# A change to a kernel

A Trainium2 kernel in Tile. Each change is traced through the code before it is run; then its result is given, and at the end why.

## The inputs

From the reference program:

~~~python
D_MODEL = 1024
BATCH = 1
SEQ = 1024
DEPTH = 1
CHUNK = 128
GM_GROUPS = 8
GM_WIDTH = 512
GM_GROUP_DIM = GM_WIDTH // GM_GROUPS
N_HEADS = 8
N_KV_HEADS = 2
HEAD_DIM = 64
Q_PER_KV = N_HEADS // N_KV_HEADS
Q_WIDTH = N_HEADS * HEAD_DIM
KV_WIDTH = N_KV_HEADS * HEAD_DIM
WINDOW = 128
BLOCK = 128
N_BRANCH = 2
D_FF = ((-(-8 * D_MODEL // 3) + 255) // 256) * 256
IN_WIDTH = 2 * GM_WIDTH + Q_WIDTH + 2 * KV_WIDTH + N_BRANCH * D_MODEL
N_MOD = 6
EPS = 1e-6
NEG_INF = -1e30
kernel_name = "hybrid_gmlp_swa_alibi_adaln_encoder"
_drawn_inputs = setup_inputs
def setup_inputs(seed: int = 0) -> dict:
    key = jax.random.key(seed)
    ks = jax.random.split(key, 20)
    f32 = jnp.float32
    def nrm(k, shape, scale):
        return jax.random.normal(k, shape, f32) * scale
    def gain(k, shape):
        return 1.0 + 0.02 * jax.random.normal(k, shape, f32)
    L, D = DEPTH, D_MODEL
    return {
        "x": nrm(ks[0], (BATCH, SEQ, D), 1.0),
        "c": nrm(ks[1], (BATCH, D), 1.0),
        "w_ada": nrm(ks[2], (L, D, N_MOD * D), 0.5 * D ** -0.5),
        "b_ada": nrm(ks[3], (L, N_MOD * D), 0.02),
        "norm1_g": gain(ks[4], (L, D)),
        "w_in": nrm(ks[5], (L, D, IN_WIDTH), D ** -0.5),
        "gm_v_g": gain(ks[6], (L, GM_WIDTH)),
        "gm_w_s": nrm(ks[7], (L, GM_GROUPS, CHUNK, CHUNK), CHUNK ** -0.5),
        "gm_b_s": gain(ks[8], (L, GM_GROUPS, CHUNK)),
        "q_norm_g": gain(ks[9], (L, HEAD_DIM)),
        "k_norm_g": gain(ks[10], (L, HEAD_DIM)),
        "attn_sink": nrm(ks[11], (L, N_HEADS), 0.5),
        "w_a": nrm(ks[12], (L, GM_WIDTH, D), GM_WIDTH ** -0.5),
        "w_b": nrm(ks[13], (L, Q_WIDTH, D), Q_WIDTH ** -0.5),
        "w_o": nrm(ks[14], (L, D, D), D ** -0.5),
        "norm2_g": gain(ks[15], (L, D)),
        "w_ffn_in": nrm(ks[16], (L, D, 2 * D_FF), D ** -0.5),
        "w_ffn_out": nrm(ks[17], (L, D_FF, D), D_FF ** -0.5),
    }
def setup_inputs(seed=0):
    import zlib
    import numpy as np
    out = dict(_drawn_inputs(seed))
    spreads = {}
    factors = {'b_ada': 2.792,
     'norm1_g': 8.0,
     'gm_v_g': 8.0,
     'gm_b_s': 8.0,
     'q_norm_g': 8.0,
     'k_norm_g': 8.0,
     'attn_sink': 8.0,
     'norm2_g': 8.0}
    for name, (base, spread) in spreads.items():
        noise = np.random.default_rng([zlib.crc32(name.encode()), seed]).standard_normal(out[name].shape)
        drawn = base * np.exp(spread * noise) if base else spread * noise
        out[name] = __import__('jax').numpy.asarray(drawn.astype(out[name].dtype))
    for name, factor in factors.items():
        out[name] = (out[name] * factor).astype(out[name].dtype)
    return out
~~~

## The kernel

This version passes the check below. Parts that the changes do not touch are left out, as marked.

~~~python
from contextlib import ExitStack
import concourse.bass as bass
import concourse.tile as tile
from concourse import mybir
from concourse.masks import make_identity
from concourse._compat import with_exitstack
F32 = mybir.dt.float32
F32R = mybir.dt.float32r
BF16 = mybir.dt.bfloat16
AF = mybir.ActivationFunctionType
ALU = mybir.AluOpType
AX = mybir.AxisListType
PSUM = bass.MemoryType.PSUM
P = 128
D = 1024
S = 1024
KT = D // P
HALF = 512
NT = HALF // P
NB = S // P
GW = 512
GROUPS = 8
HD = 64
NH = 8
NKV = 2
QPK = NH // NKV
DFF = 2816
NF = DFF // P
EPS = 1e-6
NEG = -1e30
UNIT = 1024
FA, FB, FC = 2, 1, 4
PLAIN_GATES = 2
ZEROS = (9, 1)
BIAS = 4
# ... lines 36 to 59 left out
):
# ... lines 61 to 63 left out
        def __init__(self, eng):
            self.eng = eng
        def __getattr__(self, name):
            f = getattr(self.eng, name)
            def call(*args, **kw):
                ins = f(*args, **kw)
                if in_order[0]:
                    tc.keep_in_program_order(ins)
                return ins
            return call
    V, A, G, T = (Engine(e) for e in (nc.vector, nc.scalar, nc.gpsimd, nc.tensor))
    pool = lambda name, bufs=1, **kw: tc.tile_pool(name=name, bufs=bufs, **kw)
    const = ctx.enter_context(pool("const"))
    wpool = ctx.enter_context(pool("wpool", 3))
    hpool = ctx.enter_context(pool("hpool", 4))
    mid = ctx.enter_context(pool("mid", 8))
    t2 = ctx.enter_context(pool("t2", 4))
    small = ctx.enter_context(pool("small", 4))
    dram = ctx.enter_context(tc.tile_pool(name="dram", bufs=1, space=bass.MemoryType.DRAM))
    psum = ctx.enter_context(pool("psum", 4, space=PSUM))
    n_names = [0]
    def nm(s):
        n_names[0] += 1
        return f"{s}_{n_names[0]}"
    def mm_bank():
        return psum.tile([P, 512], F32, tag="mm", name=nm("mm"))
    def at_bank():
        return psum.tile([P, 512], F32, tag="at", name=nm("at"))
    def tmp(dt=F32):
        return t2.tile([P, 512], dt, tag="t2", name=nm("t2"))
    def stream(tag):
        return t2.tile([P, 512], F32, tag=tag, name=nm(tag), bufs=2)
    def midt(dt, shape):
        return mid.tile([P, 2048], dt, tag="mid", name=nm("mid")).rearrange(
            "p (a b) -> p a b", a=shape
        )
    def hid():
        return hpool.tile([P, 2048], F32R, tag="h", name=nm("h")).rearrange(
            "p (a b) -> p a b", a=4
        )
    def sm(n, name):
        return small.tile([P, n], F32, tag=name, name=nm(name))
    def load(dst, src):
        tc.keep_in_program_order(nc.sync.dma_start(dst, src))
    def store(dst, src):
        nc.gpsimd.dma_start(dst, src)
    def ordered_store(dst, src):
        tc.keep_in_program_order(nc.gpsimd.dma_start(dst, src))
    def after(ins, prev):
        if prev is not None:
            tc.add_manual_dep(
                ins.ins, prev.ins.name,
                mybir.DependencyInfo(mybir.DependencyClass.NoSync, mybir.DependencyReason.DATA),
                reason="issue order")
        return ins
    def raw_unit(src):
        r = wpool.tile([P, UNIT], F32, tag="raw", name=nm("raw"))
        load(r, src)
        return r
    def unit(src, eng=None, raw=None):
        r = raw if raw is not None else raw_unit(src)
        h = wpool.tile([P, UNIT], F32R, tag="wh", name=nm("wh"))
        l = wpool.tile([P, UNIT], F32R, tag="wl", name=nm("wl"))
        A.copy(h, r)
        (eng or V).tensor_tensor(l, r, h.bitcast(F32), op=ALU.subtract)
        return h, l
    def mm3(out, a, b, first, last):
        T.matmul(out, a[0], b[0], start=first, stop=False)
        T.matmul(out, a[0], b[1], start=False, stop=False)
        T.matmul(out, a[1], b[0], start=False, stop=last)
    ident = const.tile([P, P], F32, tag="ident", name="ident")
    make_identity(nc, ident)
    crow = wpool.tile([P, UNIT], F32, tag="raw", name="crow")[:, :512]
    ones = const.tile([P, P], F32, tag="ones", name="ones")
    V.memset(ones, 1.0)
    zeros = const.tile([P, P], F32R, tag="zeros", name="zeros")
    V.tensor_scalar(zeros, ones, 0.0, None, op0=ALU.mult)
    V.memset(crow, 0.0)
    identr = const.tile([P, P], F32R, tag="identr", name="identr")
    V.tensor_copy(identr, ident)
    nhalf = const.tile([P, 16], F32, tag="nhalf", name="nhalf")
    V.memset(nhalf, -0.5)
    epsc = const.tile([P, 1], F32, tag="epsc", name="epsc")
    V.memset(epsc, EPS)
    cc = const.tile([P, 104], F32, tag="cc", name="cc")
    bada, g1c, g2c, bsT = cc[:, :48], cc[:, 48:56], cc[:, 56:64], cc[:, 64:72]
    ccol, silu_col = cc[:, 72:80], cc[:, 80:88]
    base = const.tile([P, 48], F32, tag="base", name="base")
    def load_cond():
        load(crow[0:2, :], c.rearrange("(a b) -> a b", a=2))
    def silu_rows():
        pcs = [at_bank() for _ in range(2)]
        for i, pc in enumerate(pcs):
            T.matmul(pc, ident[:, i : i + 1].to_broadcast([P, P]), crow, start=True, stop=True)
        return pcs
    def silu_cond(pcs, i0=0):
        for i, pc in enumerate(pcs, i0):
            A.activation(silu_c[:, i * 512 : (i + 1) * 512], pc, AF.Silu)
    mod = const.tile([P, 48], F32, tag="mod", name="mod")
    acc_mod = const.tile([P, 48], F32, tag="acc_mod", name="acc_mod")
    SH1, SC1, GT1, SH2, SC2, GT2 = (8 * i for i in range(6))
    def ada_base():
        for sc, g in ((SC1, g1c), (SC2, g2c)):
            V.scalar_tensor_tensor(out=base[:, sc : sc + 8], in0=bada[:, sc : sc + 8], scalar=1.0,
                                   in1=g, op0=ALU.add, op1=ALU.mult)
        V.tensor_scalar(base[:, GT1:SH2], bada[:, GT1:SH2], 0.5, None, op0=ALU.mult)
# ... lines 170 to 186 left out
    def ada_pair(k):
        r = midt(F32, 2)
        if k > 3:
            load(r.rearrange("p a b -> p (a b)"), w_ada1[k])
        else:
            for i in range(2):
                load(r[:, i, :], w_ada1[k, :, i * D : (i + 1) * D])
        return r
    x1d = dram.tile([D, S], F32, tag="x1d", name="x1d")
    hd = dram.tile([2, D, HALF], F32, tag="hd", name="hd")
    cd = dram.tile([P, D], F32, tag="cd", name="cd")
    pd = dram.tile([2, KT, 2, P, HALF], F32, tag="pd", name="pd")
    md = dram.tile([2, PLAIN_GATES * P, HALF], F32, tag="md", name="md")
    NP = NF // 2
    wS = dram.tile([NP, P, 4 * HALF], F32, tag="wS", name="wS")
    tA = dram.tile([NP, P, 4 * HALF], F32, tag="tA", name="tA")
    tB = dram.tile([NP, P, 4 * HALF], F32, tag="tB", name="tB")
# ... lines 204 to 206 left out
    silu_c = apool.tile([P, D], F32, tag="silu_c", name="silu_c")
    rows = apool.tile([P, GW + 2 * HD + NH], F32, tag="rows", name="rows")
    vgain, gq, gk = rows[:, :GW], rows[:, GW : GW + HD], rows[:, GW + HD : GW + 2 * HD]
    sinkb = rows[:, GW + 2 * HD :]
    gqk = apool.tile([P, HD], F32, tag="gqk", name="gqk")
    nsink = apool.tile([P, NH], F32, tag="nsink", name="nsink")
    bias = apool.tile([P, NH, 384], BF16, tag="bias", name="bias")
    def attention_constants():
        load(rows, rowv.partition_broadcast(P))
        tc.keep_in_program_order(V.scalar_tensor_tensor(
            out=gqk, in0=gq, scalar=HD ** -0.5, in1=gk, op0=ALU.mult, op1=ALU.mult))
        V.tensor_scalar(nsink, sinkb, -1.0, None, op0=ALU.mult)
    def bias_base():
        d0, d1 = tmp()[:, :384], tmp()[:, :384]
        G.iota(d0, pattern=[[1, 384]], base=-P, channel_multiplier=-1,
               allow_small_or_imprecise_dtypes=True)
        V.tensor_scalar(d1, d0, -1.0, None, op0=ALU.mult)
        V.tensor_tensor(d0, d0, d1, op=ALU.max)
        V.tensor_scalar(d1, d0, float(P), NEG, op0=ALU.is_gt, op1=ALU.mult)
        return d0, d1
    def build_bias(d0, d1, heads):
        for h in heads:
            V.scalar_tensor_tensor(
                out=bias[:, h, :], in0=d0, scalar=-(2.0 ** -(h + 1)), in1=d1, op0=ALU.mult,
                op1=ALU.add,
            )
    kbuf = apool.tile([P, 2, NKV, 5 * P], F32R, tag="kbuf", name="kbuf")
    def open_bank(bank, one, zero):
        T.matmul(bank, zero, one.unsqueeze(1).to_broadcast([P, 4, P]), start=True, stop=False)
    def keep_going(bank, one, zero, n):
        for _ in range(n):
            T.matmul(bank, zero, one.unsqueeze(1).to_broadcast([P, 4, P]), start=False, stop=False)
    def rstd(sums, n, r):
        ms = sm(5, "ms")
        V.tensor_scalar(ms[:, :n], sums, 1.0 / D, EPS, op0=ALU.mult, op1=ALU.add)
        G.tensor_tensor(r[:, :n], ms[:, :n], nhalf[:, :n], op=ALU.pow)
    def col_rstd(ss, n, r):
        pt = at_bank()
        for i in range(n):
            T.matmul(pt[:, i : i + 1], ss[:, i * P : (i + 1) * P], ones[:, 0:1], start=True, stop=True)
        rstd(pt[:, :n], n, r)
    def spread(r, n):
        bc = at_bank()
        for i in range(n):
            T.matmul(bc[:, i * P : (i + 1) * P], r[:, i : i + 1].to_broadcast([P, P]), ident,
                     start=True, stop=True)
        return bc[:, : n * P]
    def ss_tile():
        return small.tile([P, 640], F32, tag="ss", name=nm("ss"), bufs=1)
    rcol = [const.tile([P, 5], F32, tag=f"rcol{i}", name=f"rcol{i}") for i in range(4)]
    def sumsq(src, first, ss):
        if first:
            A.activation(ss, src, AF.Square)
        else:
            q = tmp()
            A.activation(q, src, AF.Square)
            V.tensor_tensor(ss, ss, q, op=ALU.add)
    def modulate(src, rb, k, sc, sh, hH, hL, dst):
        shift = mod[:, sh + k : sh + k + 1]
        V.scalar_tensor_tensor(out=dst, in0=src, scalar=mod[:, sc + k : sc + k + 1], in1=rb,
                               op0=ALU.mult, op1=ALU.mult)
        A.activation(hH, dst, AF.Identity, bias=shift)
        V.scalar_tensor_tensor(out=hL, in0=dst, scalar=shift, in1=hH.bitcast(F32),
                               op0=ALU.add, op1=ALU.subtract)
    def split(src, dh, dl, eng=None):
        A.copy(dh, src)
        (eng or V).tensor_tensor(dl, src, dh.bitcast(F32), op=ALU.subtract)
# ... lines 274 to 289 left out
    def v_tile(ps):
        vt = attp.tile([P, 2, P], F32R, tag="vt", name=nm("vt"), bufs=5)
        for h in range(NKV):
            split(ps[:, h * HD : (h + 1) * HD], vt[:, h, h * HD : (h + 1) * HD],
                  vt[:, h, (1 - h) * HD : (2 - h) * HD])
        return vt
    def k_scale(ps, r, kd):
        for h in range(NKV):
            V.scalar_tensor_tensor(
                out=kd[:, h, 0, :], in0=ps[:, h * HD : (h + 1) * HD], scalar=r[:, h : h + 1],
                in1=gqk, op0=ALU.mult, op1=ALU.mult,
            )
        V.tensor_copy(kd[:, :, 1, :], kd[:, :, 0, :])
    def k_transpose(i, kds):
        n = len(kds)
        pt = at_bank()
        for h in range(NKV):
            for a, kd in enumerate(kds):
                o = (h * n + a) * P
                T.transpose(pt[:, o : o + P], kd[:, h].rearrange("p a b -> p (a b)"), ident)
        src = pt[:, : NKV * n * P].rearrange("p (h t) -> p h t", h=NKV)
        cols = slice(i * P, (i + n) * P)
        A.copy(kbuf[:, 0, :, cols], src)
        V.tensor_tensor(kbuf[:, 1, :, cols], src, kbuf[:, 0, :, cols].bitcast(F32), op=ALU.subtract)
    def q_norm(q):
        qq = tmp()
        A.activation(qq, q, AF.Square)
        ms = sm(NH, "qms")
        V.tensor_reduce(out=ms, in_=qq.rearrange("p (h d) -> p h d", d=HD), axis=AX.X, op=ALU.add)
        V.tensor_scalar(ms, ms, 1.0 / HD, EPS, op0=ALU.mult, op1=ALU.add)
        r = sm(NH, "qrs")
        G.tensor_tensor(r, ms, nhalf[:, :NH], op=ALU.pow)
        return r
    def q_mult(q, r):
        q3 = q.rearrange("p (h d) -> p h d", d=HD)
        V.tensor_tensor(q3, q3, r.unsqueeze(2).to_broadcast([P, NH, HD]), op=ALU.mult)
    def q_split(q):
        q3 = q.rearrange("p (h d) -> p h d", d=HD)
        out = []
        for g in range(2):
            qg = q3[:, g * 4 : g * 4 + 4, :]
            qhl = attp.tile([P, 512], F32R, tag="pt", name=nm("qhl"), bufs=6)
            q4 = qhl.rearrange("p (h a d) -> p h a d", a=2, d=HD)
            split(qg, q4[:, :, 0, :], q4[:, :, 1, :])
            out.append(qhl)
        return out
    def q_transpose(qhls, qdst):
        for g, qhl in enumerate(qhls):
            pt = at_bank()
            for j in range(4):
                T.transpose(pt[:, j * P : (j + 1) * P].bitcast(F32R),
                            qhl[:, j * P : (j + 1) * P], identr)
            A.copy(qdst[:, g * 4 : g * 4 + 4, :], pt.rearrange("p (h t) -> p h t", t=P))
    def window(b, koff):
        lo = max(b - 1, 0)
        hi = min(b + 1, NB - 1)
        return lo - koff, hi - lo + 1, (lo - b + 1) * P
    act = [None]
    def scores(b, koff, kv, qs):
# ... lines 349 to 353 left out
        for j in range(QPK):
# ... lines 355 to 358 left out
            lb = attp.tile([P, 384], F32, tag="lb", name=nm("lb"), bufs=8)[:, :n]
# ... lines 360 to 365 left out
    def exps(lbs, nmx, es, kv):
        V.tensor_tensor(es, sinkb[:, kv * QPK : (kv + 1) * QPK], nmx, op=ALU.add)
        den = sm(QPK, "den")
        for j in range(QPK):
            act[0] = after(A.activation(lbs[j], lbs[j], AF.Exp, bias=nmx[:, j : j + 1], scale=-1.0,
                                        accum_out=den[:, j : j + 1]), act[0])
        act[0] = after(A.activation(es, es, AF.Exp), act[0])
        return den
    def normalise(lbs, es, den):
        V.tensor_tensor(den, den, es, op=ALU.add)
        V.reciprocal(den, den)
        for j in range(QPK):
            V.tensor_scalar(lbs[j], lbs[j], den[:, j : j + 1], None, op0=ALU.mult)
    def transposed(lbs):
        pts = []
        for c in range(0, lbs[0].shape[-1], P):
            pt = at_bank()
            for j in range(QPK):
                T.transpose(pt[:, j * P : (j + 1) * P], lbs[j][:, c : c + P], ident)
            pH = attp.tile([P, 512], F32R, tag="pt", name=nm("pH"), bufs=6)
            pL = attp.tile([P, 512], F32R, tag="pt", name=nm("pL"), bufs=6)
            split(pt, pH, pL)
            pts.append((pH, pL))
        return pts
# ... lines 390 to 404 left out
    EARLY = 6
# ... lines 406 to 408 left out
    def open_ffn():
        apool_ctx.close()
        fp = ffn_ctx.enter_context(pool("ffn"))
        fps.append(fp)
        for part in range(2):
            t = fp.tile([P, 2048], F32R, tag=f"b22{'hl'[part]}", name=nm("first"))
            firsts[part] = t
    def first_unit(i):
        r = raw_unit(w_gate[EARLY - 2 + i])
        h, l = (firsts[p][:, i * UNIT : (i + 1) * UNIT] for p in range(2))
        A.copy(h, r)
        V.tensor_tensor(l, r, h.bitcast(F32), op=ALU.subtract)
        return h, l
# ... lines 422 to 443 left out
    def ada_next(n, row=None):
        for i in range(n):
            col = ada_queue.pop(0)
            if row is None or i:
                r = raw_unit(w_ada2[col - GT1])
            else:
                r = fps[0].tile([P, UNIT], F32, tag="ru", name=nm("ru"))
                load(r, w_ada2[col - GT1])
            ada_late(r, col, silu_c if row is None else row)
    def ada_load():
        r = midt(F32, 2)
        for i in range(2):
            col = ada_queue.pop(0)
            load(r[:, i, :], w_ada2[col - GT1])
            ada_loaded.append((r[:, i, :], col))
    def halo_mod(xh, k):
        A.activation(xh[:, k, :], xh[:, k, :], AF.Identity, scale=mod[:, SC1 + k : SC1 + k + 1],
                     bias=mod[:, SH1 + k : SH1 + k + 1])
    def x_rows(hf, k):
        return xB[k * P : (k + 1) * P, :] if hf else xA[:, k * HALF : (k + 1) * HALF]
    def half(hf):
        base = hf * NT
        koff = 0 if hf == 0 else NT - 1
        if hf == 0:
# ... lines 468 to 482 left out
            wq0, wk0 = (wpool.tile([P, UNIT], F32, tag="raw", name=nm("raw")) for _ in range(2))
# ... lines 484 to 500 left out
            def square_dve(k):
                V.tensor_tensor(sq[k], xt[k], xt[k], op=ALU.mult)
            def column_sums(q, last=False):
                for i in range(NT):
                    T.matmul(total[:, i * P : (i + 1) * P], q[:, i * P : (i + 1) * P], ones,
                             start=False, stop=last and i == NT - 1)
# ... lines 507 to 527 left out
            wq, wk = ([wpool.tile([P, UNIT], F32R, tag=x, name=nm(x)) for x in ("wh", "wl")]
# ... lines 529 to 557 left out
        for k in range(KT):
            if hf == 0:
# ... lines 560 to 567 left out
                def low_part(w, w0, cs):
                    V.tensor_tensor(w[1][:, cs], w0[:, cs], w[0][:, cs].bitcast(F32), op=ALU.subtract)
# ... lines 570 to 591 left out
                def halo_four(b):
                    V.tensor_tensor(xh[:, b, :], xh[:, b, :],
                                    tot4[:, P : 2 * P].unsqueeze(1).to_broadcast([P, 4, P]), op=ALU.mult)
                    for a in range(b.start, b.stop):
                        halo_mod(xh, a)
                    A.copy(hl4[:, b, :], xh[:, b, :])
                def halo_low(b):
                    V.tensor_tensor(hl4[:, b.start + KT : b.stop + KT, :], xh[:, b, :],
                                    hl4[:, b, :].bitcast(F32), op=ALU.subtract)
                def halo_products(b, wk):
                    for a in range(b.start, b.stop):
                        o = (a % 4) * 256
                        mm3(kps[NT], (hl4[:, a, :], hl4[:, KT + a, :]),
                            [w[:, o : o + 256] for w in wk], a == 0, a == KT - 1)
# ... lines 606 to 612 left out
                if src is not None:
                    raw = raw_unit(src)
                    w_next = [wpool.tile([P, UNIT], F32R, tag=x, name=nm(x)) for x in ("wh", "wl")]
# ... lines 616 to 713 left out
        for b in range(3):
            w = 512 if hf == 0 and b < 2 else 256
            r = attp.tile([P, 512], F32, tag="pt", name=nm("kraw"), bufs=6)
# ... lines 717 to 719 left out
        def v_product(k):
            wv = wvs[k // 2]
            o = (k % 2) * 512
            for t in range(NT):
                cols = slice(t * P, (t + 1) * P)
                mm3(vps[t], (hH[k // 4][:, k % 4, cols], hL[k // 4][:, k % 4, cols]),
                     (wv[0][:, o : o + 512], wv[1][:, o : o + 512]), k == 0, k == KT - 1)
# ... lines 727 to 732 left out
        def prepare(eng=G):
            if srcs:
                units.append(unit(srcs.pop(0), eng))
        def begin_unit():
            r = raw_unit(srcs.pop(0))
            h, l = (wpool.tile([P, UNIT], F32R, tag=x, name=nm(x)) for x in ("wh", "wl"))
            A.copy(h, r)
            units.append((h, l))
            return lambda: V.tensor_tensor(l, r, h.bitcast(F32), op=ALU.subtract)
        def prepare_due():
            for _ in range(due[0]):
                prepare()
            due[0] = 0
        def gate_part(wg, pg, ks):
            for k in ks:
                kc = slice(k * P, (k + 1) * P)
                mm3(pg, (wg[0][:, kc], wg[1][:, kc]),
                    (hH[k // 4][:, k % 4, :], hL[k // 4][:, k % 4, :]), k == 0, k == KT - 1)
        def gate(wg):
            pg = mm_bank()
            gate_part(wg, pg, range(KT))
            return pg
        def u_filler(k, ts):
            wu = units[k // 2]
            if not ups:
                ups.extend(mm_bank() for _ in range(NT))
            o = (k % 2) * 512
            for t in ts:
# ... lines 761 to 768 left out
        def gate_filler(i, ks):
            if ks[0] == 0:
                gates0.append(mm_bank())
            gate_part(units[4 + i], gates0[i], ks)
            if ks[-1] == KT - 1 and i < 2:
                due[0] += 1
        fillers = [(u_filler, k, (t, t + 1)) for k in range(KT) for t in (0, 2)]
        fillers += [(gate_filler, i, (k, k + 1)) for i in range(4) for k in range(0, KT, 2)]
        def fill(n):
            for _ in range(n):
                if fillers:
                    f = fillers.pop(0)
                    f[0](*f[1:])
# ... lines 782 to 793 left out
        kdt = mid.tile([P, 2048], F32, tag="mid", name=nm("kd")).rearrange(
# ... lines 795 to 814 left out
        def q_step(s):
            i, kv = work[s]
            return scores(base + i, koff, kv, qs[i // 2][:, (i % 2) * 8 : (i % 2) * 8 + 8, :])
# ... lines 818 to 904 left out
        def gate_act(pg):
            sg = tmp()
            A.activation(sg, pg, AF.Tanh, scale=0.5)
            return sg
# ... lines 909 to 920 left out
        for d in range(KT):
# ... lines 922 to 983 left out
            if d == 4:
                h_next.extend([[hid(), hid()], [hid(), hid()]])
            if d in (2, 3):
                ada_next(2)
# ... lines 988 to 995 left out
    Q = HALF
    def fpt(name):
        return fps[0].tile([P, 2048], F32R, tag=name, name=nm(name)).rearrange("p (a b) -> p a b", a=4)
    def split_low(src, h, l):
        V.tensor_tensor(l, src, h.bitcast(F32), op=ALU.subtract)
    def split2(src, h, l):
        A.copy(h, src)
        split_low(src, h, l)
    def pool_dma(dst, src):
        nc.gpsimd.dma_start(dst, src)
    def dma(dst, src):
        nc.sync.dma_start(dst, src)
    def wtiles(n=UNIT):
        h = wpool.tile([P, UNIT], F32R, tag="wh", name=nm("wh"))
        l = wpool.tile([P, UNIT], F32R, tag="wl", name=nm("wl"))
        return h[:, :n], l[:, :n]
    gblk = {}
    tokens, tokens_late, tokens_raw = [], [], []
    def tokens_begin():
        x0, x1, m0, m1 = (midt(F32, 4) for _ in range(4))
        tokens_raw.extend(((m0, 1, 0), (x0, 0, 0), (x1, 0, 1), (m1, 1, 1)))
        shift = lambda k: mod[:, SH1 + k : SH1 + k + 1]
        (t1h, t1l), (t2h, t2l), (b22h, b22l) = ((fpt(f"{n}h"), fpt(f"{n}l")) for n in ("tt1", "tt2", "b22"))
        gblk.update(T1=(t1h, t1l), T2=(t2h, t2l), B22=(b22h, b22l))
        def low(name, src, k):
            h, l = gblk[name]
            V.tensor_tensor(l[:, k, :], src[:, k, :], h[:, k, :].bitcast(F32), op=ALU.subtract)
        def t1_sum(k):
            V.tensor_tensor(x0[:, k, :], m0[:, k, :], x0[:, k, :], op=ALU.subtract)
            A.copy(t1h[:, k, :], x0[:, k, :])
        def t2_sum(k):
            V.scalar_tensor_tensor(out=x0[:, k, :], in0=x1[:, k, :], scalar=shift(k + 4),
                                   in1=x0[:, k, :], op0=ALU.add, op1=ALU.add)
            A.copy(t2h[:, k, :], x0[:, k, :])
            A.activation(b22h[:, k, :], x1[:, k, :], AF.Identity, bias=shift(k + 4))
        def t34_sum(q, k):
            m = (m0, m1)[q]
            V.scalar_tensor_tensor(out=m[:, k, :], in0=x0[:, k, :], scalar=shift(k + 4 * q),
                                   in1=m[:, k, :], op0=ALU.subtract, op1=ALU.subtract)
        def t34_split(name, m, k):
            if k == 0:
                gblk[name] = (midt(F32R, 4), midt(F32R, 4))
            A.copy(gblk[name][0][:, k, :], m[:, k, :])
        def b22_low(k):
            V.scalar_tensor_tensor(out=b22l[:, k, :], in0=x1[:, k, :], scalar=shift(k + 4),
                                   in1=b22h[:, k, :].bitcast(F32), op0=ALU.add, op1=ALU.subtract)
# ... lines 1042 to 1058 left out
    def run_tokens(n):
        for _ in range(n):
            if tokens:
                tokens.pop(0)()
    GD = range(PLAIN_GATES, KT)
    ga_raw, gb_raw, gunits = {}, {}, {}
    gsum = []
    def load_ga(d):
        if d < KT:
            ga_raw[d] = raw_unit(w_ga[d])
    def load_gb(d):
        if d < KT:
            gb_raw[d] = raw_unit(w_gb[d])
    def gate_sums(d, u):
        if d < KT:
            if not gsum:
                gsum.append(fps[0].tile([P, UNIT], F32, tag="ru", name="gsum"))
# ... lines 1076 to 1084 left out
    def gate_source(d, u):
        return (ga_raw[d], gsum[0], gsum[0], gb_raw[d][:, Q:])[u] if u else ga_raw[d]
    def gate_high(d, u):
        if d < KT:
            gunits[d, u] = wtiles(UNIT if u < 3 else Q)
            A.copy(gunits[d, u][0], gate_source(d, u))
    def gate_low(d, u):
        if d < KT:
            split_low(gate_source(d, u), *gunits[d, u])
            if u == 3:
                load_ga(d + 2)
    STEPS = ((0, 0, "B11", "a", True), (0, 1, "B21", "b", True), (1, 0, "T2", "a", False),
             (1, 1, "T1", "c", True), (2, 1, "T3", "a", False), (2, 0, "B22", "c", False),
             (3, 0, "T4", "a", False))
    def multiply(w, part, t, o, first):
        for k in range(4):
            ks = slice(part * Q + k * P, part * Q + (k + 1) * P)
            h, l = w[0][:, ks], w[1][:, ks]
            x, y = t[0][:, k, :], t[1][:, k, :]
            for j, (p, q) in enumerate(((h, x), (h, y), (l, x))):
                T.matmul(o, p, q, start=first and k + j == 0, stop=k == 3 and j == 2,
                         skip_group_check=True)
    def gate_products(hH, hL):
# ... lines 1108 to 1110 left out
        def load_p(d):
            out = {}
            if d < KT:
                for hf in (0, 1):
                    for g in (0, 1):
                        t = out[hf, g] = stream("xs" if hf else "hs")
                        load(t, pd[hf, d, g])
            return out
        def merge(s, p):
            V.scalar_tensor_tensor(out=s, in0=s, scalar=1.0, in1=p, op0=ALU.add, op1=ALU.mult)
        run_tokens(99)
        tokens.extend(tokens_late)
        run_tokens(4)
        ps = load_p(GD[0])
# ... lines 1125 to 1153 left out
                    gate_high(d + 1, 0)
                elif i == 5:
                    merge(c22, ps[0, 1])
                elif i == 6:
                    gate_high(d + 1, 1)
                    merge(v, ps[0, 0])
                    V.tensor_tensor(merged[0][d // 4][:, d % 4, :], v, c22, op=ALU.add)
                    if d == KT - 1:
                        split(merged[0][1][:, 3, :], mH[1][:, 3, :], mL[1][:, 3, :])
                    gate_low(d + 1, 1)
                run_tokens((0, 4, 4, 4, 0, 0, 0)[i])
                if d == KT - 1:
                    if i == 2:
                        mH, mL = [hid(), hid()], [hid(), hid()]
                    if i in (2, 3, 5):
                        for k in ((0, 1), (2, 3, 4), (), (5, 6))[i - 2]:
                            split(merged[0][k // 4][:, k % 4, :], mH[k // 4][:, k % 4, :],
                                  mL[k // 4][:, k % 4, :])
                    if i == 4:
                        wo_units.append(unit(w_o[0]))
                    if i == 6:
                        wo_units.append(unit(w_o[1]))
                if (d, i) == (GD[0], 5):
                    for hf in range(2):
                        merged.append([midt(F32, 4), midt(F32, 4)])
                        pool_dma(merged[hf][0][:, :PLAIN_GATES, :],
                                 md[hf].rearrange("(a p) t -> p a t", p=P))
                if i == 1:
                    V.tensor_tensor(s, bank, s, op=ALU.add)
                    A.activation(s, s, AF.Tanh, scale=0.5)
                elif i == 4:
                    V.tensor_tensor(c22, bank, c22, op=ALU.add)
                    A.activation(c22, c22, AF.Tanh, scale=-0.5)
                    gate_low(d + 1, 0)
                elif i == 5:
                    V.tensor_tensor(v, bank, v, op=ALU.add)
                    A.activation(v, v, AF.Tanh, scale=0.5)
                elif i == 6:
                    c21 = tmp()
                    A.activation(c21, bank, AF.Tanh, scale=-0.5)
                    merge(c21, ps[1, 1])
                    V.tensor_tensor(merged[1][d // 4][:, d % 4, :], s, c21, op=ALU.add)
                    ps = load_p(d + 1)
        in_order[0] = False
        return (mH, mL), merged[1]
    wo_units = []
    def out_projection(hf, m, m_next):
        mH, mL = m
        if hf == 1:
            h2[0] = [[hid(), hid()], [hid(), hid()]]
            dst = h2[0]
            x1B.extend([midt(F32, 4), midt(F32, 4)])
            h2m.extend([midt(F32, 4), midt(F32, 4)])
        else:
            out = [[midt(F32R, 4), midt(F32R, 4)] for _ in range(2)]
            cond = midt(F32, 2)[:, 0, :]
            load(cond, cd)
        ss = ss_tile()[:, :HALF]
        def second_norm(k):
            xk = stream("hs")
            load(xk, x1d[k * P : (k + 1) * P, :HALF])
            hi, lo = (t[k // 4][:, k % 4, :] for t in dst)
            modulate(xk, rb, k, SC2, SH2, hi, lo, h2m[k // 4][:, k % 4, :])
        for d in range(KT):
            wo = wo_units.pop(0)
            if d + 2 < KT:
                wo_units.append(unit(w_o[d + 2]))
            elif hf == 0:
                wo_units.append(unit(w_o[d + 2 - KT]))
            elif d == KT - 1:
                raw1 = raw_unit(w_gate[1])
                raw2.append(raw_unit(w_gate[2]))
            if hf == 1 and d == 6:
                early.append(unit(w_gate[0], V))
            in_order[0] = hf == 0 and d < 2 or hf == 1 and d > 5
            if hf == 1 and d in (2, 5):
                early.append(first_unit(d // 3))
            xr = stream("xs")
            load(xr, x_rows(hf, d))
            pw = mm_bank()
            for k in range(KT):
                kc = slice(k * P, (k + 1) * P)
                mm3(pw, (wo[0][:, kc], wo[1][:, kc]),
                    (mH[k // 4][:, k % 4, :], mL[k // 4][:, k % 4, :]), k == 0, k == KT - 1)
            if hf == 1:
                if d == 0:
                    col_rstd(sums[0], NT, rcol[2])
                elif d == 1:
                    rb = spread(rcol[2], NT)
                for k in ((), (0,), (1, 2), (3,), (4, 5), (6,), (7,), ())[d]:
                    second_norm(k)
            else:
                ada_next((0, 0, 2, 2, 2, 2, 0, 0)[d], cond)
                split(m_next[d // 4][:, d % 4, :], out[0][d // 4][:, d % 4, :],
                      out[1][d // 4][:, d % 4, :])
            x1 = tmp() if hf == 0 else x1B[d // 4][:, d % 4, :]
            V.scalar_tensor_tensor(out=x1, in0=pw, scalar=mod[:, GT1 + d : GT1 + d + 1], in1=xr,
                                   op0=ALU.mult, op1=ALU.add)
            sumsq(x1, d == 0, ss)
            store(x1d[d * P : (d + 1) * P, hf * HALF : (hf + 1) * HALF], x1)
            if hf == 1 and d == KT - 1:
                early.append(unit(None, V, raw1))
        in_order[0] = False
        sums.append(ss)
        if hf == 0:
            return out
    half(0)
    m = gate_products(*half(1))
    m = out_projection(0, *m)
    out_projection(1, m, None)
    fp = fps[0]
    B11, B21 = ((h2[0][0][q], h2[0][1][q]) for q in range(2))
    T1, T2 = ((fpt(f"{n}h"), fpt(f"{n}l")) for n in ("tt1", "tt2"))
    RG, RU, U = {}, {}, {}
    a22 = []
    def gate_raw(f):
        r = wpool.tile([P, UNIT], F32, tag="raw", name=nm("raw"))
        dma(r, w_gate[f])
        return r
    def load_gate(f):
        if f < NF:
            RG[f] = gate_raw(f)
        else:
            fetch(f - NF)
    def load_up(f):
        if f < NF:
            RU[f] = ups[f % 2]
            dma(RU[f], w_up[f])
    def prep(f, u, part):
        g, r = RG[f], RU.get(f)
        if part == 0:
            if u == 1:
                V.tensor_tensor(ws[:, Q:], r[:, :Q], r[:, Q:], op=ALU.add)
                V.scalar_tensor_tensor(out=ws[:, :Q], in0=ws[:, Q:], scalar=-1.0, in1=g[:, :Q],
                                       op0=ALU.mult, op1=ALU.subtract)
            elif u == 2:
                V.tensor_tensor(ws[:, Q:], g[:, :Q], r[:, :Q], op=ALU.add)
                V.tensor_tensor(ws[:, :Q], g[:, Q:], ws[:, :Q], op=ALU.subtract)
            U[f, u] = wtiles(UNIT if u < 3 else Q)
            A.copy(U[f, u][0], (g, ws, ws, a22[0] if f == 0 else r[:, Q:])[u])
            return
        h, l = U[f, u]
        V.tensor_tensor(l, (g, ws, ws, a22[0] if f == 0 else r[:, Q:])[u], h.bitcast(F32), op=ALU.subtract)
        if u == 2:
            load_gate(f + 3)
        if u == 3 and f or (f, u) == (0, 2):
            load_up(f + 2)
    BLK = {"B11": B11, "B21": B21, "T1": T1, "T2": T2}
    banks, keep, hidden = {}, {}, {}
    def product(f, i):
        u, part, t, b, first = STEPS[i]
        t = BLK[t]
        if first:
            banks[f, b] = mm_bank() if b == "a" and f % 6 > 1 else at_bank()
        multiply(U[f, u], part, t, banks[f, b], first)
    def hidden_tiles(f):
        e, t = divmod(f, 2)
        if e not in hidden:
            hidden[e] = [mid.tile([P, 2048], F32, tag="mid", name=nm("hid"))]
        o = hidden[e][0]
        return [o[:, i * Q : (i + 1) * Q] for i in (2 * t, 2 * t + 1)]
    def evict(f, i):
        a, b, c = (banks.get((f, x)) for x in "abc")
        e, t = divmod(f, 2)
        if i == 0:
            keep[f, "s"] = stream("hs") if f in (4, 5) else tmp()
            A.copy(keep[f, "s"], a)
        elif i == 1:
            s = keep[f, "s"]
            V.tensor_tensor(s, b, s, op=ALU.add)
            A.activation(s, s, AF.Silu)
        elif i == 2:
            keep[f, "v"] = hidden_tiles(f)[0] if f == 1 else stream("xs")
            A.copy(keep[f, "v"], a)
        elif i == 3:
            keep[f, "c"] = hidden_tiles(f)[1] if f == 1 else stream("xs")
            A.copy(keep[f, "c"], c)
        elif i == 4:
            V.tensor_tensor(keep[f, "c"], a, keep[f, "c"], op=ALU.add)
        elif i == 5:
            v = keep[f, "v"]
            V.tensor_tensor(v, c, v, op=ALU.add)
            A.activation(v, v, AF.Silu)
        else:
            o = hidden_tiles(f)
            for t, x, y in ((o[1], keep[f, "c"], keep[f, "v"]), (o[0], a, keep[f, "s"])):
                V.scalar_tensor_tensor(out=t, in0=x, scalar=-1.0, in1=y, op0=ALU.mult, op1=ALU.mult)
    later = []
    def run_later(n):
        for _ in range(n):
            if later:
                later.pop(0)()
    def hidden_sums(f):
        e, t = divmod(f, 2)
        if t == 0:
            hidden[e].append(mid.tile([P, 2048], F32, tag="mid", name=nm("hid")))
        o, n = hidden[e]
        b = [o[:, i * Q : (i + 1) * Q] for i in range(4)]
        d = [n[:, i * Q : (i + 1) * Q] for i in range(4)]
        if t == 0:
            later.append(lambda: V.tensor_tensor(d[0], b[0], b[1], op=ALU.subtract))
            return
        pool_dma(tA[e], o)
        later.append(lambda: V.scalar_tensor_tensor(out=d[1], in0=d[0], scalar=-1.0, in1=b[3],
                                                    op0=ALU.mult, op1=ALU.subtract))
        later.append(lambda: V.tensor_tensor(d[2], b[3], b[1], op=ALU.subtract))
        later.append(lambda: (V.scalar_tensor_tensor(out=d[3], in0=d[1], scalar=-1.0, in1=b[2],
                                                     op0=ALU.mult, op1=ALU.subtract),
                              pool_dma(tB[e], n)))
    wo_raw = {}
    def load_out(e):
        wo_raw[e] = mid.tile([P, 2048], F32, tag="mid", name=nm("wo"))
        for t in range(2):
            pool_dma(wo_raw[e][:, t * UNIT : (t + 1) * UNIT], w_out[2 * e + t])
    def out_sums(e, part):
        w = wo_raw[e]
        a11, a21, a12, a22 = (w[:, i * Q : (i + 1) * Q] for i in range(4))
        out, a, b = ((a22, a21, a22), (a21, a11, a21), (a11, a22, a11), (a12, a11, a12))[part]
        V.tensor_tensor(out, a, b, op=ALU.add)
        if part == 3:
            pool_dma(wS[e], w)
    X0, X1 = x1B
    SHA = lambda k: mod[:, SH2 + k : SH2 + k + 1]
    chain = []
    def scaled(x, k, col, rb):
        V.scalar_tensor_tensor(out=x[:, k, :], in0=x[:, k, :], scalar=mod[:, SC2 + col : SC2 + col + 1],
                               in1=rb, op0=ALU.mult, op1=ALU.mult)
    def low(src, t, k):
        V.tensor_tensor(t[1][:, k, :], src, t[0][:, k, :].bitcast(F32), op=ALU.subtract)
    def t1_sum(k):
        V.tensor_tensor(X0[:, k, :], h2m[0][:, k, :], X0[:, k, :], op=ALU.subtract)
        A.copy(T1[0][:, k, :], X0[:, k, :])
    def t2_sum(k):
        V.scalar_tensor_tensor(out=X0[:, k, :], in0=X1[:, k, :], scalar=SHA(k + 4),
                               in1=X0[:, k, :], op0=ALU.add, op1=ALU.add)
        A.copy(T2[0][:, k, :], X0[:, k, :])
    def t34_sum(q, k):
        m = h2m[q][:, k, :]
        V.scalar_tensor_tensor(out=m, in0=X0[:, k, :], scalar=SHA(k + 4 * q), in1=m,
                               op0=ALU.subtract, op1=ALU.subtract)
        A.copy(BLK[("T3", "T4")[q]][0][:, k, :], m)
    def b22_low(k):
        t = BLK["B22"]
        V.scalar_tensor_tensor(out=t[1][:, k, :], in0=X1[:, k, :], scalar=SHA(k + 4),
                               in1=t[0][:, k, :].bitcast(F32), op0=ALU.add, op1=ALU.subtract)
    def b22_high(k):
        A.activation(BLK["B22"][0][:, k, :], X1[:, k, :], AF.Identity, bias=SHA(k + 4))
    def chain_12(rb):
        for k in range(4):
            chain.append(lambda k=k: scaled(X0, k, k, rb))
            chain.append(lambda k=k: t1_sum(k))
            chain.append(lambda k=k: scaled(X1, k, k + 4, rb))
            if k:
                chain.append(lambda k=k: low(X0[:, k - 1, :], T2, k - 1))
            chain.append(lambda k=k: low(X0[:, k, :], T1, k))
            chain.append(lambda k=k: t2_sum(k))
        chain.append(lambda: low(X0[:, 3, :], T2, 3))
    def chain_rest():
        def new_block(name):
            BLK[name] = (midt(F32R, 4), midt(F32R, 4))
        BLK["B22"] = (fpt("b22h"), fpt("b22l"))
        for name, q in (("T3", 0), ("T4", 1)):
            for k in range(4):
                chain.append(lambda k=k, q=q, name=name: (k or new_block(name), t34_sum(q, k)))
                if k:
                    chain.append(lambda k=k, q=q, name=name:
                                 low(h2m[q][:, k - 1, :], BLK[name], k - 1))
            chain.append(lambda q=q, name=name: low(h2m[q][:, 3, :], BLK[name], 3))
    def run_chain(n):
        for _ in range(n):
            if chain:
                chain.pop(0)()
    AHEAD = {(2, 0): 1, (3, 0): 1, (3, 1): 1, (4, 0): 1, (4, 1): 1}
    FIRST = {(0, 3): (4, (), 0), (1, 3): (4, (0, 1), 0), (0, 2): (0, (2, 3), 0), (1, 2): (2, (), 1),
             (0, 4): (2, (), 1), (0, 5): (2, (), 0), (1, 4): (2, (), 2), (1, 5): (0, (), 2),
             (0, 6): (0, (), 2), (1, 6): (0, (), 2)}
    order = [(0, 1), (0, 2), (1, 1), (1, 2), (0, 3), (1, 3)]
    order += [(f, u) for f in range(2, NF) for u in range(1 if f < EARLY else 0, 4)]
    steps = list(FIRST) + [(f, i) for f in range(2, NF) for i in range(2 if f < EARLY else 0, 7)]
    place = {fu: n for n, fu in enumerate(order)}
    parts = [(fu, p) for fu in order for p in range(2)]
    done = [0]
    def prepare(to, n=99):
        while n and done[0] < min(len(parts), 2 * to + 2):
            (f, u), p = parts[done[0]]
            prep(f, u, p)
            done[0] += 1
            n -= 1
    def out_row(e, t, d):
        return w_out[2 * e + t][:, d * Q : (d + 1) * Q]
    def blk(x, i):
        return lambda e: x[e][:, i * Q : (i + 1) * Q]
    OUT = (
        (lambda e: out_row(e, 0, 0), blk(tA, 0), 1, True),
        (lambda e: out_row(e, 1, 0), blk(tA, 2), 1, False),
        (blk(wS, 1), blk(tB, 2), 0, True),
        (lambda e: out_row(e, 1, 1), blk(tB, 3), 0, False),
        (blk(wS, 3), blk(tB, 0), 1, True),
        (blk(wS, 0), blk(tB, 1), 1, False),
        (blk(wS, 2), blk(tA, 3), 1, False),
    )
    work = [(i, e) for i in range(7) for e in range(NP)]
    raws, ready = {}, {}
    outp = []
    def fetch(n):
        if n < len(work):
            i, e = work[n]
            if outp:
                r = outp[0].tile([P, UNIT], F32, tag="raw2", name=nm("raw2"))
            else:
                r = wpool.tile([P, UNIT], F32, tag="raw", name=nm("raw"))
            raws[n] = r
            dma(r[:, :Q], OUT[i][0](e))
            dma(r[:, Q:], OUT[i][1](e))
    def split_step(n):
        if n < len(work):
            if n % 5 < 3:
                ready[n] = wtiles()
            else:
                ready[n] = [outp[0].tile([P, UNIT], F32R, tag=f"o{x}", name=nm(f"o{x}"), bufs=2)
                            for x in "hl"]
            split2(raws[n], *ready[n])
    with tc.manual_schedule():
        U[4, 0], U[5, 0], U[0, 0], U[1, 0] = early
        buf = mid.tile([P, 2048], F32, tag="mid", name=nm("ws"))
        ws, ups = buf[:, :UNIT], (buf[:, UNIT:], fp.tile([P, UNIT], F32, tag="ru", name="ru"))
        g3 = gate_raw(3)
        load_gate(0)
        load_up(0)
        load_up(1)
        product(0, 0)
        U[2, 0] = wtiles()
        split2(raw2[0], *U[2, 0])
        evict(0, 0)
        load_gate(1)
        product(0, 1)
        col_rstd(sums[1], NT, rcol[3])
        evict(0, 1)
        U[3, 0] = wtiles()
        split2(g3, *U[3, 0])
        load_gate(2)
        product(1, 0)
        rb = spread(rcol[3], NT)
        evict(1, 0)
        a22.append(ss_tile()[:, :Q])
        dma(a22[0], w_up[0][:, Q:])
        prepare(0, 1)
        chain_12(rb)
        for f in range(1, EARLY):
            for i in range(2):
                if (f, i) == (1, 0):
                    continue
                product(f, i)
                run_chain(2)
                evict(f, i)
                run_chain(1)
                prepare(2, AHEAD.get((f, i), 0))
        run_chain(99)
        chain_rest()
        for f, i in steps:
            product(f, i)
            u = place[f, STEPS[i][0]]
            if (f, i) == (NF - 1, 4):
                split_step(0)
            copies = f > 1 and i in (0, 2, 3)
            if copies:
                evict(f, i)
            if f < 2:
                ops, rows, n = FIRST[f, i]
                copies = i == 2
                if copies:
                    evict(f, i)
                prepare(99, min(n, 1))
                run_chain(ops)
                for k in rows:
                    b22_high(k)
                for k in range(4) if (f, i) == (0, 2) else ():
                    b22_low(k)
                prepare(99, max(n - 1, 0))
            else:
                prepare(u + 2, 1)
            if not copies:
                evict(f, i)
            if 1 < f < EARLY or f > 1 and i == 6:
                prepare(u + 2, 1)
            if i == 6:
                hidden_sums(f)
            elif f > 2:
                run_later(1)
            if f >= EARLY:
                e, p = divmod(7 * (f - EARLY) + i, 10)
                if e < NP and p == 0:
                    load_out(e)
                if e < NP and p == 5:
                    later.extend(lambda e=e, p=p: out_sums(e, p) for p in range(4))
            if (f, i) == (NF - 1, 5):
                split_step(1)
        ffn_ctx.close()
        outp.append(ctx.enter_context(pool("outp", 9)))
        run_later(99)
        for n in range(3, 12):
# ... lines 1555 to 1559 left out
        def load_acc(q, hf):
            acc[q][hf] = midt(F32, 4)
            pool_dma(acc[q][hf], x1d[q * HALF : (q + 1) * HALF, hf * HALF : (hf + 1) * HALF]
                .rearrange("(a p) t -> p a t", p=P))
        def load_first_acc(d):
            if d == 0:
                acc[0][0] = midt(F32, 4)
            dma(acc[0][0][:, d, :], x1d[d * P : (d + 1) * P, :HALF])
        def put(q, hf, d, cs=slice(0, Q)):
            (dma if (q, hf) == (0, 1) else pool_dma)(
                outT[(4 * q + d) * P : (4 * q + d + 1) * P, hf * HALF + cs.start : hf * HALF + cs.stop],
                acc[q][hf][:, d, cs])
# ... lines 1572 to 1593 left out
        def finish_rest(i, d):
            if i == 3:
                o = acc[0][1][:, d, :]
                V.scalar_tensor_tensor(out=o, in0=c1[:, d, :], scalar=mod[:, GT2 + d : GT2 + d + 1],
                                       in1=o, op0=ALU.mult, op1=ALU.add)
            elif i == 5:
                for x in (e4, e7):
                    V.tensor_tensor(x[:, d, :], last5[d], x[:, d, :], op=ALU.add)
        def second_row(d):
            for hf, x in enumerate((e4, e7)):
                o = acc[1][hf][:, d, :]
                V.scalar_tensor_tensor(out=o, in0=x[:, d, :], scalar=ngt[:, d : d + 1], in1=o,
                                       op0=ALU.mult, op1=ALU.add)
                put(1, hf, d)
# ... lines 1608 to 1610 left out
        def step_mm(n, d, cs=slice(0, Q), out=None):
            i, e = work[n]
            _, _, b, first = OUT[i]
            o = sets[b][d] if out is None else out
            opens = first and e == 0 if out is None else e == NP - 2
            w = ready[n]
            ds, ts = slice(d * P, (d + 1) * P), slice(Q + cs.start, Q + cs.stop)
            for j, (p, q) in enumerate(((0, 0), (0, 1), (1, 0))):
                T.matmul(o[:, cs], w[p][:, ds], w[q][:, ts], start=opens and j == 0,
                         stop=e == NP - 1 and j == 2, skip_group_check=True)
        sets = {}
        for n, (i, e) in enumerate(work):
# ... lines 1623 to 1641 left out
            if 8 <= n < 24 and n % 2 == 0:
                r = wpool.tile([P, UNIT], F32, tag="raw", name=nm("raw"))
# ... lines 1644 to 1666 left out
    def ft(w):
        k, n = w.shape
        return w.reshape(k // 128, 128, n // 128, 128).transpose(2, 1, 0, 3).reshape(n // 128, 128, k)
    def tm(w, kk):
        k, n = w.shape
        return w.reshape(k // 128 // kk, kk, 128, n).transpose(0, 2, 1, 3).reshape(-1, 128, kk * n)
    def col(v):
        return v.reshape(-1, 128).T
# ... lines 1675 to 1708 left out
def kernel(**inputs):
# ... lines 1710 to 1716 left out
    for name, a in _layout(inputs).items():
        arrays[f"in_{name}_dram"] = a
        args.append(nc.dram_tensor(f"in_{name}_dram", a.shape, _mybir.dt.from_np(a.dtype), kind="ExternalInput").ap())
    args.append(nc.dram_tensor("out_0_dram", (1024, 1024), _mybir.dt.float32, kind="ExternalOutput").ap())
# ... lines 1721 to 1726 left out
~~~

## The check

Each version is built for the chip and then run in the instruction-level simulator with its race detector on. The run must end, and the outputs must be finite and agree with the reference within bounds. A version can fail by a data race, a semaphore race, a deadlock, NaN or inf, wrong values, a read of memory that it has not written, or a refusal by the build. The simulator fills memory that was never written with NaN and refuses most reads of bytes that still belong to an earlier tile. Tile gives a tile its slot at its first write; tiles of one tag take their slots in the order in which the code first writes them, while other ready work may be reordered; a deadlock over slots is found when the kernel is built.

## Change 1, to the kernel above

~~~diff
--- before.py
+++ after.py
@@ -1351,6 +1351,8 @@
         b = [o[:, i * Q : (i + 1) * Q] for i in range(4)]
         d = [n[:, i * Q : (i + 1) * Q] for i in range(4)]
         if t == 0:
+            if f < NF - 2:
+                later.extend([lambda: None] * 2)
             later.append(lambda: V.tensor_tensor(d[0], b[0], b[1], op=ALU.subtract))
             return
         pool_dma(tA[e], o)
~~~

### Trace

1. The only hunk is in `hidden_sums`, branch `t == 0`. For even `f < NF - 2 = 20` it pushes two `lambda: None` onto `later` before the lambda that writes `d[0]`. It emits no instruction. It delays by two pops everything behind it in that queue: `d[0..3]`, the `tB` store, and `out_sums` with its `wS` store. The buffers touched are `hidden[e]` (o and n) and `wo_raw[e]` (w), all tag "mid" of pool `mid`, 8 slots.

2. Does the data order still hold? `later` is one FIFO, so `d[0]` precedes `d[1]`, `d[2]`, `d[3]` and `pool_dma(tB[e], n)`. `run_later(99)` follows the loop, so nothing is dropped before the output products. This closes on `later.pop(0)()`.

3. Which "mid" tiles stay alive through the loop? `buf` (`ws` and `ups[0]`) serves `prep` for every f. T3 and T4 are made by `BLK[name] = (midt(F32R, 4), midt(F32R, 4))`, four tiles, and `STEPS` reads them at every f. `X0`, `X1` and both `h2m` tiles end with the chain: `FIRST` runs 16 chain operations by (1,4), and `chain_rest` holds 16. So 5 tiles are permanent and 3 slots remain for o, n and w.

4. Lifetimes in the `manual_schedule` order are as follows. o[e] runs from `evict(2e, 6)` (hidden[0] earlier) to `d[3]`. n[e] runs from `d[0]` to the `tB` store. w[e] runs from `load_out(e)` to `pool_dma(wS[e], w)` in part 3. One pop happens per step with i < 6 and f > 2, and it comes before `load_out` or `later.extend` of that step.

5. First trips with the new queue. At f=3, i=2..5, the pops are N, N, d0(0), d1(0); live are o0, o1, n0, which is 3. At f=4 d2(0) and d3(0) free o0 and n0, then N, N; o2 is written at i=6. At f=5 the pops d0(1)..d3(1) give o1, o2, n1 = 3 and then o2 alone. At f=6 the pops are N (then w0 loads), N, d0(2), d1, d2, d3; the peak is o2, w0, n2 = 3. This part fits.

6. At f=7 the four `out_sums(0)` run at i=0..3, w0 is freed, and w1 loads at i=3 (count 10). Then N, N. At f=8 the pops are d0(3), d1, d2, d3, and two parts of `out_sums(1)`. At i=6 o4 is written and w2 loads (count 20): w1, o4, w2 = 3. This also fits.

7. At f=9 the pops are the last two parts for w1, N, N, d0(4) and the first part for w2. `out_sums(2)` was queued at count 25. At f=10 the other three parts of w2 run at i=0..2, freeing w2, and w3 loads at count 30: o4, n4, w3 = 3. Then d1, d2, d3 of e=4 free o4 and n4. At i=6 o5 is written and the queue becomes N, N, d0(5).

8. f=11: count is 35 + i. At i=0 N pops, then `out_sums(3)` is queued, giving N, d0(5), s0, s1, s2, s3. At i=1 N pops; at i=2 d0(5) pops and n5 goes live, so w3, o5, n5 = 3. Pops s0, s1, s2 follow at i=3, 4, 5. After the i=5 pop the count is 40, `divmod(40, 10)` is (4, 0), and `load_out(4)` writes w4. That makes 5 + 4 = 9 live tiles in 8 slots.

9. Can one of them be released without the new load? w3 needs s3, whose `pool_dma(wS[e], w)` comes later and is issued on the same GpSimd queue behind w4's DMA. o5 and n5 still wait for `evict(11, 6)` and d1..d3 of e=5, and for the `tA` store of o5 and the `tB` store of n5, both also later on that queue. T3, T4 and `ws` are needed through f=21. So the load waits for a slot that only later work in the fixed order frees.

10. Does the same count trip the code without the pads? There, d0(5) pops at count 35, s0..s3 at counts 36..39, and w3 is freed before `load_out(4)` at 40: o5, n5, w4 = 3. The two pads are exactly what pushes s3 past it.

11. Weighing: data order is intact and no operand is new. The over-subscription at (11, 5) is certain in the fixed order and would be met as a slot deadlock when the kernel is built. The forecast is a deadlock.

Verdict before the run: it deadlocks (chance of passing: 4 in 100).

### Result

The version deadlocked.

~~~text
DeadlockException: Deadlock detected!
Tile wo_1305_7348 (needed by I-7349, InstDMACopy from kernel.py::1005) is waiting for a slot of tag 'mid' of pool 'mid' (bufs=8); all of that tag's slots are held by hid_1290_7236, hid_1291_7240, mid_1143_6013, mid_1144_6014, mid_1151_6084, mid_1152_6085, wo_1283_7164, ws_1102_5730.
Tile raw_1330_7540 (needed by I-7541, InstDMACopy from kernel.py::1007) is waiting for a slot of tag 'raw' of pool 'wpool' (bufs=3); all of that tag's slots are held by raw_1279_7140, raw_1297_7275, raw_1313_7408.
If the tiles on a line above must be live at the same time, raise bufs= for their tag or give some of them another tag.
  line 1723, in kernel: with _tile.TileContext(nc) as tc:
~~~

## Trying a fix

Steps 8 and 9 found it. `wo_1305` is w4; `hid_1290` and `hid_1291` are o5 and n5, `wo_1283` w3, the four `mid_` tiles T3 and T4, `ws_1102` `buf`. s3 pops at count 42, so the load must move from residue 0 to 2. `raw_1330` is likely a consequence.

~~~diff
--- before.py
+++ after.py
@@ -1545,5 +1545,5 @@
             if f >= EARLY:
                 e, p = divmod(7 * (f - EARLY) + i, 10)
-                if e < NP and p == 0:
+                if e < NP and p == 2:
                     load_out(e)
                 if e < NP and p == 5:
~~~

At count 42 the pop runs s3 before `load_out(4)`, leaving o5, n5, w4. Recounted over counts 0 to 111, the three spare slots are never exceeded; the tightest new spot is count 62, with w5, o7 and w6. Each load still precedes its sums, queued at residue 5, and e = 10 loads at 102. Both pads stay. The risks are a slip in this count, which has no spare slot, and the `raw` line, which this change should not cause. Chance of passing: 88 in 100.

The patched version passed the check.

The pass bears out the recounted slots, with both pads kept; the patched version was not run on a chip. The patch cures the fault for the check: s3 now releases its tile before the new load at count 42. It gives up two counts of the lead that each `load_out` had over its sums, leaving three. Count 62 is no tighter than others; counts 37 and 42 also have three such tiles live. The reading of the `raw` line as a consequence fits the pass.

## Why change 1 failed

The deciding rule comes from the build's message and from the fixed order of `manual_schedule`: with `bufs=8`, a ninth live tile waits for a release, and that release must not stand behind the waiting write. Before the change, s3 popped at count 39, one count before `load_out(4)` at 40. That gap of one protected the lines, and the pads used it up.

On a chip. The build stops while the instructions are being ordered, so no program exists and nothing reaches a chip.

The trace in hindsight. The forecast was right. Step 8 decided it, on the pop sequence at f=11 and the count of 40 at i=5; step 3 supplied the five permanent tiles, and step 9 the missing release. These steps hold when the queue is recounted, as do step 10's counts 35 and 36 to 39 without pads. The message lists the holders that step 9 expected. Step 1's even delay of two pops is not exact, because the pads of successive even f add up and pops on an empty queue absorb part of the delay: s0..s3 of e=0 pop at counts 7 to 10 with and without the pads, and d1 of e=3 moves by one pop, from count 14 to 15. Nothing rested on it, since the later steps replay the queue. The trace did not foresee the second line, for tag `raw`; the patched version passed with no edit to that tag. None of the deciding steps rested on left-out lines.

To carry over. When entries are added to a deferred-work FIFO drained once per step, replay the pops up to each fixed-step load and check that, where all slots of the tag would be held, an entry releasing an old tile still pops before the new tile is first written.
